# A change to a kernel

A Trainium2 kernel in raw Bass. Each change is traced through the code before it is run; then its result is given, and at the end why.

## The inputs

From the reference program:

~~~python
D_MODEL = 1024
BATCH = 1
SEQ = 512
DEPTH = 1
DEC_BATCH = 1
DEC_SEQ = 1024
PAST_LEN = 128
D_RWKV = 512
RWKV_HEAD = 64
RWKV_HEADS = D_RWKV // RWKV_HEAD
W_LORA = 32
A_LORA = 32
G_LORA = 96
GN_EPS = 64e-5
C_CONV = 512
CONV_W = 31
LN_EPS = 1e-5
N_BRANCHES = 2
N_EXPERTS = 16
D_FF_EXPERT = 1024
CAPACITY_FACTOR = 2
RMS_EPS = 1e-6
RWKV_COLS = 3 * D_RWKV + 2 * W_LORA + 2 * A_LORA + G_LORA
IN_COLS = RWKV_COLS + 2 * C_CONV + N_BRANCHES * D_MODEL
kernel_name = "hybrid_rwkv7_conformer_ec_moe_encoder"
_drawn_inputs = setup_inputs
def setup_inputs(seed: int = 0) -> dict:
    key = jax.random.key(seed)
    ks = jax.random.split(key, 32)
    L, D, E, F = DEPTH, D_MODEL, N_EXPERTS, D_FF_EXPERT
    f32 = jnp.float32
    nrm = lambda k, shape, s: jax.random.normal(k, shape, f32) * s
    return {
        "x_prompt": nrm(ks[0], (BATCH, SEQ, D), 1.0),
        "x_sample": nrm(ks[1], (DEC_BATCH, DEC_SEQ, D), 1.0),
        "norm_mix": 1.0 + nrm(ks[2], (L, D), 0.05),
        "w_in": nrm(ks[3], (L, D, IN_COLS), D ** -0.5),
        "shift_mu_prev": jax.random.uniform(ks[4], (L, RWKV_COLS), f32, 0.0, 0.5),
        "shift_mu_next": jax.random.uniform(ks[5], (L, RWKV_COLS), f32, 0.0, 0.5),
        "decay_w0": jax.random.uniform(ks[6], (L, 2, D_RWKV), f32, -5.0, -1.0),
        "decay_up": nrm(ks[7], (L, 2, W_LORA, D_RWKV), 0.1),
        "iclr_a0": nrm(ks[8], (L, 2, D_RWKV), 0.1),
        "iclr_up": nrm(ks[9], (L, 2, A_LORA, D_RWKV), 0.1),
        "gate_up": nrm(ks[10], (L, G_LORA, D_RWKV), G_LORA ** -0.5),
        "k_k": 0.85 + nrm(ks[11], (L, D_RWKV), 0.05),
        "k_a": 1.0 + nrm(ks[12], (L, D_RWKV), 0.05),
        "r_k": nrm(ks[13], (L, RWKV_HEADS, RWKV_HEAD), 0.1),
        "lnx_w": 1.0 + nrm(ks[14], (L, D_RWKV), 0.05),
        "lnx_b": nrm(ks[15], (L, D_RWKV), 0.02),
        "w_o_rwkv": nrm(ks[16], (L, D_RWKV, D), D_RWKV ** -0.5),
        "dw_kernel": nrm(ks[17], (L, CONV_W, C_CONV), CONV_W ** -0.5),
        "dw_bias": nrm(ks[18], (L, C_CONV), 0.02),
        "conv_ln_w": 1.0 + nrm(ks[19], (L, C_CONV), 0.05),
        "conv_ln_b": nrm(ks[20], (L, C_CONV), 0.02),
        "w_o_conv": nrm(ks[21], (L, C_CONV, D), C_CONV ** -0.5),
        "w_out": nrm(ks[22], (L, D, D), D ** -0.5),
        "norm_ffn": 1.0 + nrm(ks[23], (L, D), 0.05),
        "router_w": nrm(ks[24], (L, D, E), D ** -0.5),
        "router_b": nrm(ks[25], (L, E), 0.01),
        "exp_w_gate": nrm(ks[26], (L, E, D, F), D ** -0.5),
        "exp_w_up": nrm(ks[27], (L, E, D, F), D ** -0.5),
        "exp_w_down": nrm(ks[28], (L, E, F, D), F ** -0.5),
        "norm_final": 1.0 + nrm(ks[29], (D,), 0.05),
    }
def setup_inputs(seed=0):
    import zlib
    import numpy as np
    out = dict(_drawn_inputs(seed))
    spreads = {}
    factors = {'decay_up': 4.592,
     'iclr_a0': 3.725,
     'k_k': 3.644,
     'k_a': 2.898,
     'lnx_w': 3.434,
     'lnx_b': 7.835,
     'dw_bias': 4.051,
     'conv_ln_b': 5.72,
     'router_b': 25.484,
     'conv_ln_w': 3.485,
     'norm_ffn': 2.703}
    for name, (base, spread) in spreads.items():
        noise = np.random.default_rng([zlib.crc32(name.encode()), seed]).standard_normal(out[name].shape)
        drawn = base * np.exp(spread * noise) if base else spread * noise
        out[name] = __import__('jax').numpy.asarray(drawn.astype(out[name].dtype))
    for name, factor in factors.items():
        out[name] = (out[name] * factor).astype(out[name].dtype)
    return out
~~~

## The kernel

This version passes the check below. Parts that the changes do not touch are left out, as marked.

~~~python
import numpy as np
import concourse.bass as bass
from concourse import mybir
from contextlib import ExitStack
F32 = mybir.dt.float32
U32 = mybir.dt.uint32
F32R = mybir.dt.float32r
ALU = mybir.AluOpType
ACT = mybir.ActivationFunctionType
AXIS = mybir.AxisListType
P = 128
D = 1024
KD = D // P
# ... lines 14 to 16 left out
NB = T // BLK
DR = 512
HEADS, HD = 8, 64
HP = DR // P
# ... lines 21 to 24 left out
CT = CC // P
TAPS = 31
PAD = TAPS // 2
E = 16
FF = 1024
CAP = [2 * T_PROMPT // E, 2 * T_SAMPLE // E]
CH = 64
NCH = T // CH
# ... lines 33 to 54 left out
for _name, _n in (("mask_a", 4 * HD), ("mask_b", 4 * HD), ("mask_y", 2 * HD), ("level", 2 * HD),
                  ("own", 4), ("ident_pair", HD), ("eye", 16 * 16), ("keep", 2 * NCH)):
# ... lines 57 to 59 left out
def constants():
# ... lines 61 to 70 left out
    for d in range(2):
        after = t[:, None] > t[None, :] if d == 0 else t[:, None] < t[None, :]
# ... lines 73 to 75 left out
        keep = np.ones((P, NCH))
        keep[:, T_PROMPT // CH - 1 if d == 0 else T_PROMPT // CH] = 0
        put("keep", keep, d * NCH)
    for n, b in enumerate((16, 32)):
        row, col = t[:, None] // b, t[None, :] // b
        put("level", np.tile((row % 2 == 0) & (col == row + 1), (2, 1)), n * HD)
# ... lines 82 to 115 left out
    g.banks = ctx.enter_context(nc.psum_tensor("bank", [P, 8 * BLK], F32))
    g.bank = [g.banks[:, i * BLK:(i + 1) * BLK] for i in range(8)]
# ... lines 118 to 173 left out
def taps_at(s):
    for i, at in enumerate(GROUP_AT):
        n = s - at - 5
        if 0 <= n:
            first = [0, 3, 7, 11, 15, 19, 23, 27, 31] if i < CT - 1 else [0, 3, 7, 11, 15, 20, 26, 31]
            if n + 1 < len(first):
                return [(i, tap) for tap in range(first[n], first[n + 1])]
# ... lines 181 to 244 left out
def scan_front(nc, a, g):
# ... lines 246 to 254 left out
    bank = g.bank
# ... lines 256 to 291 left out
    def products(pe, d, j, first, second):
# ... lines 293 to 295 left out
        for hp in L4:
            for r in ROWS:
                if d == 0:
                    nc.tensor.matmul(bank[first][r, hp * P:(hp + 1) * P], KB[d][u][r, hp, 1, c],
                                     AR[d][u][r, hp, :, c], start=True, stop=True)
                else:
                    nc.tensor.matmul(bank[first][r, hp * P:hp * P + CH], KB[d][u][r, hp, 1, c],
# ... lines 303 to 371 left out
def project(nc, a, g, block, e):
    with ExitStack() as ctx:
# ... lines 374 to 427 left out
        bank = lambda t, b: g.bank[3 * (t % 2) + b]
# ... lines 429 to 549 left out
        def _(pe):
# ... lines 551 to 559 left out
            def first(t, b, k):
# ... lines 561 to 566 left out
            def part(t, b, ks):
                for k in ks:
                    if t == 0 and k % 2 == 0:
                        pe.wait_ge(h_split, 4 * b + k // 2 + 1)
                    mm = first(t, b, k)
# ... lines 572 to 1061 left out
MIX_TILES = 2 * KD
QT = BLK // P
def scan(nc, a, g, block, e):
    with ExitStack() as ctx:
# ... lines 1066 to 1109 left out
        bank = g.bank
# ... lines 1111 to 1524 left out
        def _(dve):
            tt = nc.vector.tensor_tensor
            ident = mk("ident_pair").unsqueeze(1).to_broadcast([P, HP, HD])
            def started():
                for d in DIRS:
                    for par, r in enumerate(ROWS):
                        keep = mk("keep", d * NCH, NCH)[r, :].unsqueeze(2).to_broadcast([HD, NCH, HP])
                        tt(decay[:, d, :, :, par], g.ends[r, d, :, :].rearrange("p h c -> p c h"), keep, ALU.mult)\
# ... lines 1533 to 1687 left out
def mixing(nc, a, g):
    SLOTS = MIX_TILES * NB
    SEG = 2 * E
    with ExitStack() as ctx:
# ... lines 1692 to 1720 left out
        top, top_p = sb("x_top", [48, CAP[1]]), sb("x_top_p", [48, CAP[0]])
        place, place_p = sb("x_place", [48, CAP[1]], U32), sb("x_place_p", [48, CAP[0]], U32)
        first, first_p = sb("x_first", [48, CAP[1]]), sb("x_first_p", [48, 2 * CAP[0]])
# ... lines 1724 to 1749 left out
        far_row = sem("x_far_row")
# ... lines 1751 to 1763 left out
        score_bank = g.bank[7]
# ... lines 1765 to 1774 left out
        squares_at = lambda j: (range(j - KD - 3, j - KD - 2) if KD + 3 <= j < MIX_TILES - 1 else
                                range(4, KD - 1) if j == MIX_TILES - 1 else ())
        with nc.Block() as block:
            @block.sync
            def _(sp):
                def load_w(s):
                    if s >= 2:
                        sp.wait_ge(w_split, s - 1)
                    sp.dma_start(w[s % 2], a["w_mix"][s % MIX_TILES, :, :]).then_inc(w_in[s % 2], 16)
# ... lines 1784 to 1826 left out
                for s in range(SLOTS):
                    n, j = divmod(s, MIX_TILES)
# ... lines 1829 to 1858 left out
            def _(pool):
# ... lines 1860 to 1882 left out
                def fetch_far():
                    pool.wait_ge(far_row, 1)
# ... lines 1885 to 1887 left out
                    pool.indirect_dma_start(g.tokens[1][:], None, g.h2_far, bass.IndirectOffsetOnAxis(ap=g.row[1][:], axis=0))\
                      .then_inc(g.fetched, 16)
                def fetch_near():
# ... lines 1891 to 1893 left out
                    pool.indirect_dma_start(g.tokens[0][:, 0:D // 2], None, g.h2.rearrange("t (x c) -> (t x) c", x=2),
                                            bass.IndirectOffsetOnAxis(ap=g.row[0][:], axis=0)).then_inc(g.fetched, 16)
# ... lines 1896 to 1902 left out
                pool.dma_start(norm[:], a["norms"][0:1, :].to_broadcast([P, D])).then_inc(c_in, 16)
                for i in range(CT):
                    conv_low(0, i)
                low(0)
                low(1)
                for s in range(SLOTS):
                    n, j = divmod(s, MIX_TILES)
                    if s + 1 < SLOTS and by_pool(s + 1):
                        if not by_pool(s):
                            pool.wait_ge(w_split, s + 1)
                        low(s + 1)
                    if n + 1 < NB:
                        if 3 <= j < 3 + QT:
                            both(n + 1, j - 3)
                        if 5 <= j < 5 + QT:
                            shift_extra(n + 1, j - 5)
                        if KD + 1 <= j < KD + 1 + QT:
                            weigh(n + 1, j - KD - 1)
                    else:
                        for o in squares_at(j):
                            if o >= 1:
                                fold_square(o)
                pool.wait_ge(c_in, 48)
                fetch_far()
                for q in range(QT):
                    x_norm(NB - 1, q)
                fetch_near()
            @block.tensor
            def _(pe):
                def gate_up(n, q):
                    pe.wait_ge(sg_in, 16 * (n + 1))
                    if n == 0 and q == 0:
                        pe.wait_ge(gup_in, 16)
                    if q >= 2:
                        pe.wait_ge(done, QT * n + q - 1)
                    elif n >= 2:
                        pe.wait_ge(*((x_copied, QT * (n - 1)) if q == 0 else (filled, n - 1)))
                    elif n == 1:
                        pe.wait_ge(done, QT * n - 1 + q)
                    nc.tensor.matmul(gate_bank(q)[:], sg[:, cols(q)], gup[:], start=True, stop=True).then_inc(gate, 1)
                def turn(n, q):
                    t = QT * n + q
                    pe.wait_ge(done, t + 1)
                    if q == 0 and n >= 2:
                        pe.wait_ge(x_copied, QT * (n - 1))
                    if t >= 1:
                        pe.wait_ge(y_split, t)
                    for hp in range(HP):
                        mm = nc.tensor.transpose(turn_bank[:, cols(hp)], ya[q][:, cols(hp)], g.c("ident"))
                    mm.then_inc(turned, 1)
                def mean(n):
                    pe.wait_ge(cv_in, 16 * n)
                    if n >= 2:
                        pe.wait_ge(lg_copied, n - 1)
                    for i in range(CT):
                        mm = nc.tensor.matmul(small_bank[:], g.c("ones"), cv[:, i, :], start=(i == 0),
                                              stop=(i == CT - 1))
                    mm.then_inc(c_mean, 1)
                def var(n):
                    pe.wait_ge(c_centred, CT * n)
                    for i in range(CT):
                        pe.wait_ge(c_squared, later(n, i) + 1)
                        mm = nc.tensor.matmul(small_bank[:], g.c("ones"), sq[i][:], start=(i == 0), stop=(i == CT - 1))
                    mm.then_inc(c_var, 1)
                def logits(n, half):
                    pe.wait_ge(x_done, KD * n + 4 * half + 4)
                    if half == 0:
                        pe.wait_ge(c_rooted, min(n + 1, NB - 1))
                        if n == NB - 1:
                            pe.wait_ge(lg_copied, NB - 1)
                    for group in range(4):
                        k = 4 * half + group
                        mm = nc.tensor.matmul(small_bank[2 * E * group:2 * E * group + 2 * E, :], rw_wide[:, k, :], xt[:, k, :],
                                              start=(half == 0), stop=(half == 1))
                    if half == 1:
                        mm.then_inc(scored, 1)
                def turn_logits(n):
                    pe.wait_ge(lg_copied, n + 1)
                    if n + 1 < NB:
                        pe.wait_ge(done, QT * (n + 2))
# ... lines 1983 to 1988 stand in the diff
                    mm.then_inc(lg_turned, 1)
                def turn_x(n, q):
                    pe.wait_ge(x_done, KD * (n + 1))
                    out = x_bank
                    if n == NB - 1:
                        out = end_bank(q)
                        pe.wait_ge(x_copied, QT * n + max(q - 1, 0))
                    elif q >= 1:
                        pe.wait_ge(x_copied, QT * n + q)
                    else:
                        pe.wait_ge(done, QT * (n + 2))
                        pe.wait_ge(y_split, QT * (n + 2))
                    for k in range(KD):
                        mm = nc.tensor.transpose(out[:, cols(k)], xt[:, k, cols(q)], g.c("ident"))
                    mm.then_inc(x_turned, 1)
                def sum_squares(last):
                    if last:
                        pe.wait_ge(x_tile_squared, KD)
                    else:
                        pe.wait_ge(x_folded, KD - 2)
                        pe.wait_ge(x_copied, QT * (NB - 1))
                    v = square_at(KD - 1) if last else sq[3]
                    for q in range(QT):
                        out = last_bank if last else sum_bank
                        mm = nc.tensor.matmul(out[:, q:q + 1], v[:, cols(q)], g.c("ones", 0, 1), start=True,
                                              stop=True)
                    mm.then_inc(x_summed, 1)
                def turn_aff(n):
                    pe.wait_ge(weighed, n + 1)
                    for q in range(QT):
                        mm = nc.tensor.transpose(score_bank[0:E, cols(q)], aff[:, q, :], g.c("ident"))
                    mm.then_inc(aff_t, 1)
                def turn_picks(n, best, where):
                    slots, r = CAP[n], slice(SEG * n, SEG * n + E)
                    pe.wait_ge(picked, 2 - n)
                    ident = g.c("ident", at=SEG * n, n=E, rows=r)
                    nc.tensor.transpose(score_bank[0:slots, 0:E], best[r, :], ident)
                    nc.tensor.transpose(score_bank[:, E:2 * E], where[r, :], ident).then_inc(picked_t, 1)
                def product(out, s, at, high, low, first, last, k):
                    c = slice(at * P, (at + 1) * P)
                    nc.tensor.matmul(out[:], w_high[s % 2][:, c], high[:, k, :], start=first, stop=False)
                    nc.tensor.matmul(out[:], w_high[s % 2][:, c], low[:, k, :], start=False, stop=False)
                    return nc.tensor.matmul(out[:], w_low[s % 2][:, c], high[:, k, :], start=False, stop=last)
                def branch_c(s, n, j):
                    pe.wait_ge(w_split, s + 1)
                    if j >= 2:
                        pe.wait_ge(ab_read, KD * n + j - 1)
                    elif n >= 1:
                        pe.wait_ge(x_done, KD * (n - 1) + (6, 8)[j])
                    for i in range(CT):
                        if j == 0:
                            pe.wait_ge(c_split, CT * n + i + 1)
                        mm = product(ab_bank(j)[1], s, HP + i, c_high, c_low, i == 0, i == CT - 1, i)
                    mm.then_inc(halves, 1)
                def branch_y(s, n, j):
                    if j == 0:
                        pe.wait_ge(y_split, QT * (n + 1))
                    for k in range(HP):
                        mm = product(ab_bank(j)[0], s, k, y_high, y_low, k == 0, k == HP - 1, k)
                    mm.then_inc(tiles, 1)
                def out(s, n, o):
                    pe.wait_ge(w_split, s + 1)
                    if o < 4:
                        pe.wait_ge(ab_read, KD * n + (7, 8)[o // 2])
                    else:
                        pe.wait_ge(x_done, KD * n + o - 3)
                    for k in range(KD):
                        if o == 0:
                            if k == KD - 1 and n + 1 < NB:
# ... lines 2058 to 2065 stand in the diff
                gate_up(0, 0)
                gate_up(0, 1)
                turn(0, 0)
                gate_up(0, 2)
                turn(0, 1)
                gate_up(0, 3)
                turn(0, 2)
                branch_c(0, 0, 0)
                turn(0, 3)
                branch_c(1, 0, 1)
                for s in range(SLOTS):
                    n, j = divmod(s, MIX_TILES)
                    more, back = n + 1 < NB, n >= 1
                    if j < KD:
                        if s >= 2:
                            branch_c(s, n, j)
                        branch_y(s, n, j)
                        if j == 0 and back:
                            logits(n - 1, 1)
                        if j < QT and back:
                            turn_x(n - 1, j)
                        if j == 1 and back:
                            turn_logits(n - 1)
                        if j == 2 and more:
                            mean(n + 1)
                        if j == 6 and back:
                            turn_aff(n - 1)
                        if j == 4 and more:
                            var(n + 1)
                    else:
                        o = j - KD
                        out(s, n, o)
                        if o == (4 if more else 6):
                            pe.wait_ge(rw_done, 2)
                            logits(n, 0)
                        if more:
                            if 3 <= o < 3 + QT:
                                turn(n + 1, o - 3)
# ... lines 2104 to 2109 stand in the diff
                turn_logits(n)
                turn_x(n, 0)
                turn_x(n, 1)
                turn_aff(n)
                turn_x(n, 2)
                turn_x(n, 3)
                turn_picks(0, top_p, first_p)
            @block.scalar
            def _(act):
                def high(s):
                    act.wait_ge(w_in[s % 2], 16 * (s // 2 + 1))
                    if s >= 2:
                        act.wait_ge(tiles, s - 1)
                    nc.scalar.activation(w_high[s % 2][:], w[s % 2], ACT.Copy).then_inc(w_high_done, 1)
                def mix_high(n, j):
                    i = KD * n + j
                    act.wait_ge(mixed, i + 1)
                    if n >= 1 and j == 0:
                        act.wait_ge(tiles, MIX_TILES * n)
                    nc.scalar.activation(m_high[:, j, :], ga[i % 3][:], ACT.Copy).then_inc(m_high_done, 1)
                def conv_squares(n):
                    for i in range(CT):
                        act.wait_ge(c_centred, later(n, i) + 1)
                        if n >= 2:
                            act.wait_ge(summed, QT * (n - 1))
                        nc.scalar.activation(sq[i][:], cv[:, i, :], ACT.Square).then_inc(c_squared, 1)
                def conv_root(n):
                    act.wait_ge(c_var, n)
                    nc.scalar.activation(cinv[:], small_bank[:], ACT.Sqrt, bias=g.c("eps", 2, 1), scale=1.0 / CC)\
                      .then_inc(c_rooted, 1)
                def conv_silu(n):
                    for i in range(CT):
                        act.wait_ge(c_normed, later(n, i) + 1)
                        nc.scalar.activation(cv[:, i, :], cv[:, i, :], ACT.Silu, bias=g.v("conv_ln_b", i),
                                             scale=g.v("conv_ln_w", i)).then_inc(c_silu, 1)
                def conv_high(n):
                    if n >= 1:
                        act.wait_ge(tiles, MIX_TILES * (n - 1) + KD)
                    for i in range(CT):
                        if n >= 1:
                            act.wait_ge(c_silu, later(n, i) + 1)
                        nc.scalar.activation(c_high[:, i, :], cv[:, i, :], ACT.Copy).then_inc(c_high_done, 1)
                def square(n, q):
                    act.wait_ge(centred, later(n, q) + 1)
                    act.wait_ge(c_var, n)
                    nc.scalar.activation(sq[q][:], ya[q][:], ACT.Square).then_inc(squared, 1)
                def root(n, q):
                    act.wait_ge(summed, later(n, q) + 1)
                    nc.scalar.activation(small[q][:, 2, :], small[q][:, 1, :], ACT.Sqrt, bias=g.c("eps", 1, 1),
                                         scale=1.0 / HD).then_inc(rooted, 1)
                def y_top(n, q):
                    act.wait_ge(turned, QT * n + q + 1)
                    if n >= 1 and q == 0:
                        act.wait_ge(tiles, MIX_TILES * (n - 1) + KD)
                    nc.scalar.activation(y_high[:, :, cols(q)], turn_bank.rearrange("p (h c) -> p h c", c=P), ACT.Copy)\
                      .then_inc(y_high_done, 1)
                def logits_out(n):
                    act.wait_ge(scored, n + 1)
                    nc.scalar.activation(lgt[:], small_bank[:], ACT.Copy).then_inc(lg_copied, 1)
                def x_square(n, q):
                    t = QT * n + q
                    act.wait_ge(x_turned, t + 1)
                    if n >= 1 and q == 0:
                        act.wait_ge(weighed, n)
                    if t >= 2:
                        act.wait_ge(h_stored[q % 2], 16 * (t // 2))
                    nc.scalar.activation(h[q % 2][:], x_bank, ACT.Square, accum_out=rs[:, 0, q:q + 1]).then_inc(x_squared, 1)
                def x_copy(n, q):
                    t = QT * n + q
                    act.wait_ge(x_squared, t + 1)
                    if t >= 2:
                        act.wait_ge(x_stored[q % 2], 16 * (t // 2))
                        act.wait_ge(h_done, t - 1)
                    nc.scalar.activation(x[q % 2][:], x_bank, ACT.Copy).then_inc(x_copied, 1)
                def x_root(n, q):
                    act.wait_ge(x_squared, QT * n + q + 1)
                    nc.scalar.activation(rs[:, 1, q:q + 1], rs[:, 0, q:q + 1], ACT.Sqrt, bias=g.c("eps", 0, 1),
                                         scale=1.0 / D).then_inc(x_rooted, 1)
                def tile_square(o):
                    n = NB - 1
# ... lines 2190 to 2231 left out
                for s in range(SLOTS):
                    n, j = divmod(s, MIX_TILES)
# ... lines 2234 to 2279 left out
                act.wait_ge(tiles, MIX_TILES * (NB - 1) + KD)
                nc.scalar.activation(g.first_high[:], g.ahead[0][:], ACT.Copy).then_inc(g.w_high_done, 1)
            @block.vector
            def _(dve):
                ch = Chain(dve, dve_step)
                tt, ts, stt = nc.vector.tensor_tensor, nc.vector.tensor_scalar, nc.vector.scalar_tensor_tensor
                def mix(n, j):
# ... lines 2287 to 2291 left out
                    dve.wait_ge(tiles, MIX_TILES * n + j + 1)
# ... lines 2293 to 2303 left out
                def add_x(n, o):
                    i = KD * n + o
                    dve.wait_ge(tiles, MIX_TILES * n + KD + o + 1)
# ... lines 2307 to 2370 left out
                def soften(n):
# ... lines 2372 to 2374 left out
                    ch.link(tt(lg[:], score_bank[:, 0:QT * E].rearrange("p (q e) -> p q e", e=E), per(2), ALU.mult))
# ... lines 2376 to 2383 left out
                def fill(n):
                    dve.wait_ge(aff_t, n + 1)
                    if n < NB - 1:
                        ins = nc.vector.tensor_copy((score[tail, :], score[lead, :])[n], score_bank[0:E, :])
                    else:
                        half = BLK // 2
                        nc.vector.tensor_copy(score_p[lead, :], score_bank[0:E, 0:half])
                        ins = nc.vector.tensor_copy(score_p[tail, :], score_bank[0:E, half:BLK])
# ... lines 2392 to 2397 left out
                def join(best, where, first, pick, rest, diff, here, far, width):
                    back = slice(None, None, -1)
                    slots = where.shape[1]
                    twice = lambda v: v.unsqueeze(1).to_broadcast([E, first.shape[1] // slots, slots])
                    places = first[here, :].rearrange("p (x c) -> p x c", c=slots)
                    ch.link(nc.vector.tensor_copy(first[pairs, 0:slots], where[pairs, :]))
                    ch.link(nc.vector.tensor_copy(rest[here, :], best[far, :]))
                    ch.link(tt(pick[here, :], best[here, :], rest[here, back], ALU.is_ge))
                    ch.link(tt(best[here, :], best[here, :], rest[here, back], ALU.max))
                    ch.link(nc.vector.tensor_copy(rest[here, :], first[far, 0:slots]))
                    ch.link(stt(diff[here, :], rest[here, back], float(width), first[here, 0:slots], ALU.add, ALU.subtract))
                    ch.link(tt(diff[here, :], diff[here, :], pick[here, :], ALU.mult))
                    stt(places, twice(rest[here, back]), float(width), twice(diff[here, :]), ALU.add, ALU.subtract)\
                        .then_inc(picked, 1)
                def keep(n):
                    dve.wait_ge(picked_t, 2 - n)
                    r = slice(0, CAP[n])
                    if n == 0:
                        ts(g.pair[:], score_bank[:, E:2 * E], 2.0, g.c("pair_sum", HD, 1), ALU.mult, ALU.add)
                    nc.vector.tensor_copy(g.gate[r, n, :], score_bank[r, 0:E])
                    ts(g.index[r, n, :], score_bank[r, E:2 * E], float(T_PROMPT * n), None, ALU.add).then_inc(kept, 1)
                pairs, lead, tail = slice(0, 48), slice(0, E), slice(SEG, SEG + E)
                dve.wait_ge(g.s_const, 32)
                finish(0, 0)
                finish(0, 1)
                for q in range(2, QT):
                    y_rest(0, q - 2)
                    finish(0, q)
                y_rest(0, 2)
                y_rest(0, 3)
                dve.wait_ge(c_in, 48)
                ch.link(nc.vector.memset(rw_wide[:], 0.0))
                tt(rw_wide[:, :, 0:E], rw[:], g.vec[:, VEC["norm_ffn"][0]:VEC["norm_ffn"][0] + KD].unsqueeze(2)
                   .to_broadcast([P, KD, E]), ALU.mult).then_inc(rw_done, 1)
                nc.vector.tensor_reduce(add_groups[:], g.c("ident").rearrange("p (g e) -> p e g", g=4)[:, 0:E, :], AXIS.X,
                                        ALU.add).then_inc(rw_done, 1)
                nc.vector.memset(score[:], -1.0)
                ch.link(nc.vector.memset(score_p[:], -1.0))
                for s in range(SLOTS):
                    n, j = divmod(s, MIX_TILES)
                    more, back = n + 1 < NB, n >= 1
                    if j == 0 and back:
                        add_x(n - 1, KD - 1)
                    elif 1 <= j <= KD:
                        mix(n, j - 1)
                    elif j > KD:
                        add_x(n, j - KD - 1)
                    if s >= 1 and s + 1 < SLOTS and not by_pool(s + 1):
                        low(s + 1)
                    if 1 <= j <= KD:
                        mix_low(n, j - 1)
                    if back:
                        if 1 <= j < 1 + QT:
                            x_invert(n - 1, j - 1)
                            x_norm(n - 1, j - 1)
                        if j == 4:
                            soften(n - 1)
                        if j == 5:
                            weights(n - 1)
                        if j == 7:
                            fill(n - 1)
                    if more:
                        if j == 3:
                            conv_centre(n + 1)
                        if j == 5:
                            conv_invert(n + 1)
                        if j in (6, 7):
                            conv_normalise(n + 1, 2 * (j - 6), 2 * (j - 6) + 2)
                        if 4 <= j < 4 + QT:
                            add_bonus(n + 1, j - 4)
                        at = j - KD
                        if 4 <= at < 4 + QT:
                            y_rest(n + 1, at - 4)
                        if 1 <= at <= QT:
                            variance(n + 1, at - 1)
                        if 0 <= at < QT:
                            centre(n + 1, at)
                        if 1 <= at <= QT:
                            normalise(n + 1, at - 1)
                        if 2 <= at < 2 + QT:
                            finish(n + 1, at - 2)
                        if at in (6, 7):
                            for i in range(2):
                                conv_low(n + 1, 2 * (at - 6) + i)
                    elif j >= KD:
                        rounds = range(3 * (j - KD), min(3 * (j - KD) + 3, CAP[1] // 8))
                        dve.wait_ge(filled, n)
                        for m in rounds:
# ... lines 2486 to 2497 stand in the diff
                fill(n)
                dve.wait_ge(filled, NB)
                for m in range(CAP[0] // 8):
                    pick_eight(score_p, top_p, place_p, pairs, m)
                join(top_p, place_p, first_p, pick_p, rest_p, diff_p, lead, tail, BLK // 2)
                keep(0)
                dve.wait_ge(kept, 2)
                nc.vector.tensor_copy(g.row[0][:], g.pair[:, 0:1]).then_inc(g.rows_ready, 1)
def experts(nc, a, g):
    SLOTS = CAP[0] + CAP[1]
    UNITS, RING = 12, 6
    with ExitStack() as ctx:
        sb = lambda name, shape, dt=F32: ctx.enter_context(nc.sbuf_tensor(name, shape, dt))
        sem = nc.alloc_semaphore
        w = g.ahead + [sb(f"e_w{n}", [P, 2048]) for n in range(len(g.ahead), RING)]
        w_high = [g.first_high] + [sb(f"e_w_high{n}", [P, 2048], F32R) for n in range(1, RING)]
        w_low = [sb(f"e_w_low{n}", [P, 2048], F32R) for n in range(RING)]
        xe = g.tokens
        tokens_p = xe[0][:, 0:D // 2]
        h2_halves = g.h2.rearrange("t (x c) -> (t x) c", x=2)
        xt = sb("e_xt", [P, KD, 2, SLOTS], F32R)
        hid_parts = sb("e_hid_parts", [P, KD, 2 * SLOTS], F32R)
        fold = sb("e_fold", [CAP[0], D])
        hid = [sb(f"e_hid{j}", [P, SLOTS]) for j in range(2)]
        sums = [sb(f"e_sums{j}", [P, 2, SLOTS]) for j in range(2)]
        act_ = [sb(f"e_act{j}", [P, SLOTS]) for j in range(2)]
        ye = [sb(f"e_y{n}", [CAP[n], D]) for n in range(2)]
        row = g.row
        last_row = [sb(f"e_last_row{n}", [CAP[n], 1], U32) for n in range(2)]
        put = [sb(f"e_put{n}", [CAP[n], 1], U32) for n in range(2)]
        wt = [sb(f"e_wt{n}", [CAP[n], 1]) for n in range(2)]
        w_in = g.w_ahead + [sem(f"e_w_in{n}") for n in range(len(g.ahead), RING)]
        turned, x_high, x_split = (sem(f"e_{n}") for n in ("turned", "x_high", "x_split"))
        rows_ready, fetched, w_high_done, w_split = g.rows_ready, g.fetched, g.w_high_done, sem("e_w_split")
        up_done, copied, summed, silu_done, hid_done, hid_high_done, hid_split = (
            sem(f"e_{n}") for n in ("up_done", "copied", "summed", "silu_done", "hid_done", "hid_high_done", "hid_split"))
        down_done, scaled, added, weights_ready, folded, joined = (
            sem(f"e_{n}") for n in ("down_done", "scaled", "added", "weights_ready", "folded", "joined"))
        FT = FF // P
        NT, LAST = T // P, E - 1
        x_out = [w[t // 2][:, (t % 2) * D:(t % 2 + 1) * D] for t in range(NT)]
        norm, junk = sb("e_norm", [P, D]), sb("e_junk", [P, D])
        stats = sb("e_stats", [P, NT + 2, 4])
        x_in, norm_in, gathered, stored, put_out = (
            [sem(f"e_x_in{t}") for t in range(NT)], sem("e_norm_in"), sem("e_gathered"), sem("e_stored"), sem("e_put_out"))
        squared, rooted, inverted, normed = (sem(f"e_{n}") for n in ("squared", "rooted", "inverted", "normed"))
        merged, row_squared, row_rooted, row_inverted, row_normed = (
            sem(f"e_{n}") for n in ("merged", "row_squared", "row_rooted", "row_inverted", "row_normed"))
        def upcoming(e, n):
            return (e, n) if n < UNITS else (e + 1, n - UNITS)
        with nc.Block() as block:
            @block.sync
            def _(sp):
                def load(e):
                    for n in range(UNITS):
                        if not isinstance(e, int) or n >= RING:
                            apart(sp, g, w_split, e * UNITS + (n - RING + 1))
                        if isinstance(e, int) and e == 0 and n < 2:
                            continue
                        if isinstance(e, int) and e == 0 and n == 2:
                            sp.wait_ge(fetched, 32)
                        sp.dma_start(w[n % RING][:], a["ew"][e, n, :, :]).then_inc(w_in[n % RING], 16)
                repeat(sp, E, load)
                sp.dma_start(norm[:], a["norms"][1:2, :].to_broadcast([P, D])).then_inc(norm_in, 16)
                sp.wait_ge(added, LAST * 32)
                for t in range(NT):
                    if t % 2 == 0:
                        sp.wait_ge(w_split, LAST * UNITS + RING + t // 2 + 1)
                    sp.dma_start(x_out[t], g.xacc[t * P:(t + 1) * P, :]).then_inc(x_in[t], 16)
                for t in range(NT):
                    sp.wait_ge(normed, t + 1)
                    sp.dma_start(a["out"][t * P:(t + 1) * P, :], x_out[t]).then_inc(stored, 16)
                sp.wait_ge(stored, 16 * NT)
                sp.wait_ge(put_out, 32)
            @block.gpsimd
            def _(pool):
                def fetch(e):
                    apart(pool, g, rows_ready, e + 1)
                    apart(pool, g, turned, 4 * e)
                    pool.indirect_dma_start(tokens_p, None, h2_halves, bass.IndirectOffsetOnAxis(ap=row[0][:], axis=0))\
                      .then_inc(fetched, 16)
                    pool.indirect_dma_start(xe[1][:], None, g.h2_far, bass.IndirectOffsetOnAxis(ap=row[1][:], axis=0))\
# ... lines 2580 to 2603 left out
            def _(pe):
                def product(out, left, right, first, last):
                    nc.tensor.matmul(out, left[0], right[0], start=first, stop=False)
# ... lines 2607 to 2766 left out
            def _(dve):
                tt = nc.vector.tensor_tensor
                def rows(e):
                    dve.wait_ge(fetched, e * 32)
                    nc.vector.tensor_copy(row[0][:], g.pair[:, bass.ds(e, 1)])
                    nc.vector.tensor_copy(row[1][:], g.far[:, bass.ds(e, 1)]).then_inc(rows_ready, 1)
# ... lines 2773 to 2886 left out
def encoder(nc, a):
# ... lines 2888 to 2891 left out
    with ExitStack() as ctx:
        allocate(nc, ctx, g)
        with ExitStack() as mix:
            keep = lambda name, shape: ctx.enter_context(nc.sbuf_tensor(name, shape, F32))
            g.ends = keep("ends", [P, 2, HP, NCH])
            g.bonus = keep("bonus", [P, T // P, HEADS])
            def share_tiles():
                g.gate = ctx.enter_context(nc.sbuf_tensor("gate", [P, 2, E], F32, side="right"))
                g.index = ctx.enter_context(nc.sbuf_tensor("index", [P, 2, E], U32, side="right"))
                g.far = ctx.enter_context(nc.sbuf_tensor("far", [P, E], U32, side="right"))
# ... lines 2902 to 2919 left out
            g.ahead = [keep(f"ahead{n}", [P, 2048]) for n in range(2)]
            g.tokens = [keep(f"tokens{n}", [P, D]) for n in range(2)]
            g.first_high = ctx.enter_context(nc.sbuf_tensor("first_high", [P, 2048], F32R))
            g.row = [ctx.enter_context(nc.sbuf_tensor(f"row{n}", [P, 1], U32)) for n in range(2)]
            g.rows_ready, g.fetched, g.w_high_done = (
                ctx.enter_context(nc.semaphore(n)) for n in ("rows_ready", "fetched", "w_high_done"))
# ... lines 2926 to 2983 left out
~~~

## The check

Each version is built for the chip and then run in the instruction-level simulator with its race detector on. The run must end, and the outputs must be finite and agree with the reference within bounds. A version can fail by a data race, a semaphore race, a deadlock, NaN or inf, wrong values, a read of memory that it has not written, or a refusal by the build. The simulator fills memory that was never written with NaN and refuses most reads of bytes that still belong to an earlier tile.

## Change 1, to the kernel above

~~~diff
--- before.py
+++ after.py
@@ -1983,6 +1983,7 @@
                     else:
                         pe.wait_ge(filled, n)
                         pe.wait_ge(kept, 1)
+                        pe.wait_ge(far_row, 1)
                     for q in range(QT):
                         mm = nc.tensor.matmul(score_bank[:, q * E:(q + 1) * E], lgt[:, cols(q)], add_groups[:],
                                               start=True, stop=True)
@@ -2058,8 +2059,6 @@
                                 for q in range(2):
                                     gate_up(n + 1, q)
                             pe.wait_ge(m_split, KD * n + k + 1)
-                        if o == KD - 1 and k == KD // 2 and n == NB - 1:
-                            turn_picks(1, top, first)
                         mm = product(out_bank(o), s, k, m_high, m_low, k == 0, k == KD - 1, k)
                     mm.then_inc(tiles, 1)
                 pe.wait_ge(g.s_const, 32)
@@ -2104,6 +2103,7 @@
                             if o in (3, 4):
                                 gate_up(n + 1, o - 1)
                 n = NB - 1
+                turn_picks(1, top, first)
                 sum_squares(False)
                 logits(n, 1)
                 sum_squares(True)
@@ -2486,12 +2486,11 @@
                             pick_eight(score, top, place, pairs, m)
                         if j == MIX_TILES - 2:
                             join(top, place, first, pick, rest, diff, tail, lead, BLK)
-                        if j == MIX_TILES - 1:
-                            keep(1)
-                            nc.vector.tensor_copy(g.far[:], score_bank[:, E:2 * E])
-                            nc.vector.tensor_copy(g.row[1][:], score_bank[:, E:E + 1]).then_inc(far_row, 1)
                 n = NB - 1
                 add_x(n, KD - 1)
+                keep(1)
+                nc.vector.tensor_copy(g.far[:], score_bank[:, E:2 * E])
+                nc.vector.tensor_copy(g.row[1][:], score_bank[:, E:E + 1]).then_inc(far_row, 1)
                 inverts()
                 soften(n)
                 weights(n)
~~~

### Trace

1. The hunks in order.
   - `turn_logits`, last-block branch: PE gains `pe.wait_ge(far_row, 1)` before the matmuls into `score_bank` (`g.bank[7]`).
   - `out`: the call `turn_picks(1, top, first)` at `o == KD - 1`, `k == KD // 2`, `n == NB - 1` goes away.
   - After the PE slot loop: `turn_picks(1, top, first)` now precedes `sum_squares(False)`.
   - DVE: `keep(1)` and the copies to `g.far` and `g.row[1]` (increment of `far_row`) leave slot `j == MIX_TILES - 1` and follow `add_x(n, KD - 1)`.

2. Does the move close a wait cycle? The DVE tail is now `add_x(n, 7)`, then `keep(1)`. `add_x` waits `tiles >= MIX_TILES*n + KD + 7 + 1`, that is 16n+16, the last `out` product. That product previously contained `turn_picks(1)`; now it waits only on `w_split` and `x_done`. For o = 7 it wants `x_done >= KD*n + 4`, supplied by earlier `add_x` calls. So `tiles` reaches 16n+16 without anything from `keep(1)`.

3. `turn_picks(1)` waits `picked >= 2 - 1 = 1`. The increment is the last instruction of `join(top, ...)`, at `j == MIX_TILES - 2`, j = 14. In DVE order this lies before slot 15 and before `add_x(n, 7)`. PE reaches the call after its last `out`, and DVE reaches `join` needing from PE only `tiles` for `add_x(n, 5)` at j = 14. The wait is met.

4. `keep(1)` waits `picked_t >= 2 - 1 = 1`, incremented by the second transpose of `turn_picks(1)`. PE issues it right after the loop, ahead of `sum_squares(False)`. No PE instruction between the last product and that transpose waits on DVE work after `add_x`. Would DVE then be stuck before `inverts()`? No, `keep(1)` completes.

5. What of slot 15 on DVE, which lost these lines? `rounds` for j = 15 is range(21, min(24, CAP[1]//8)). CAP[1] = 2*1024/16 = 128, so the limit is 16 and the range is empty; rounds end at j = 13 (15..15). `top` and `first` are final at j = 14.

6. Readers of bank 7: `turn_picks(1)` writes columns 0:E and E:2E; `keep(1)` reads them, then `g.far` and `g.row[1]` copies read E:2E. The next PE write there is `turn_logits(n)`, whose columns 0:64 overlap. Formerly the wait `kept >= 1` was the printed guard: `kept` increments on the `ts` of `keep(1)`, which precedes the two copies. Could the matmul collide with the `row[1]` copy? The added `far_row >= 1` wait sits on the last copy. VectorE's queue is strict FIFO in the Trainium skill's PSUM page, and each engine update fires on completion, so the last copy's completion covers the earlier readers.

7. The last other users of bank 7 before `turn_picks(1)`: `turn_aff(n - 1)` wrote it at j = 6 and `fill(n - 1)` read it. DVE waits `filled >= n` before rounds, and `picked >= 1` follows, so the transposes come after that read. Does `sum_squares`, now next, share the bank? `sum_bank` and `last_bank` are defined in omitted lines; before the change `turn_picks(1)` data stayed live through `sum_squares` only if `keep(1)` lagged. `sum_squares(False)` waits `x_folded >= KD - 2` and `x_copied >= QT*(NB-1)`, neither covering `keep(1)`. If `sum_bank` were in bank 7 it would race. The name `score_bank` alone denotes bank 7 among printed lines, and the rest cannot be read.

8. Does the tail cycle through `inverts()`? Its body is omitted; it presumably consumes `sum_squares` results, which PE issues after `turn_picks(1)` without needing DVE beyond `add_x`: `logits(n, 1)` wants `x_done >= KD*n + 8`, from `add_x(n, 7)`, issued before `keep(1)`. `sum_squares(True)` wants `x_tile_squared`, from the scalar side. `turn_logits(n)` wants `lg_copied`, `filled >= n`, `kept` and `far_row`; all arrive before `inverts()`. `soften(n)` then reads the logits.

9. The Pool side: `fetch_far` waits `far_row >= 1` after its slot loop, then gathers via `g.row[1]`, and after it `x_norm` and `fetch_near`. It starts later. Could DVE before `far_row` need Pool's `x_norm`? Pool's `fold_square` calls lie in its slot loop, ahead of `fetch_far`. The moved DVE lines need none of the later Pool work. `far_row` is a counter with one increment and waits at 1 from Pool and now PE; no clear is printed. `far_row` is created in the same `mixing` scope, so the name resolves in `_(pe)`.

10. `keep(0)` later waits `picked_t >= 2` and `kept` ends at 2, unchanged. Values are the same since `top` and `first` are not rewritten in between. The riskiest access is `turn_logits(n)` overwriting bank 7, closed by `pe.wait_ge(far_row, 1)`. The forecast is a pass, with the hidden sum banks as the remaining doubt.

Verdict before the run: it passes the check (chance of passing: 85 in 100).

### Result

The version passed the check.

## Why change 1 passed

A near version failed with a data race:

~~~text
PsumBankConflict: PSUM bank conflict (core 0): PE WRITE(bank) and the earlier DVE READ(bank) both use PSUM bank 7, partitions 0-31, and nothing orders them: the earlier instruction is DVE instruction #1322 and engine PE is only synchronized with DVE instructions through #1320.
Prior Instruction I-19109 : DVE TensorCopy out=[dt.uint32@row1_set:[[1, 128], [1, 1]]] in=[dt.float32@bank_set+3600:[[4096, 128], [1, 1]]]  update:S[x_far_row]++1
[cut]
~~~

From that version to this one:

~~~diff
--- before.py
+++ after.py
@@ -1984,4 +1984,5 @@
                         pe.wait_ge(filled, n)
                         pe.wait_ge(kept, 1)
+                        pe.wait_ge(far_row, 1)
                     for q in range(QT):
                         mm = nc.tensor.matmul(score_bank[:, q * E:(q + 1) * E], lgt[:, cols(q)], add_groups[:],
~~~

The weak point is bank 7 between DVE's last read and PE's next write. `keep(1)` increments `kept` on its `ts`; the copies to `g.far` and `g.row[1]` follow and also read `score_bank`. `turn_logits(n)` then writes columns 0:64, over the E:2E they read. So `kept >= 1` leaves two reads uncovered.

In the original kernel these copies stood before `add_x(n, KD - 1)`. `logits(n, 1)` waits `x_done >= KD*n + 8`, which by its count that `add_x` supplies (the increment is in lines left out), so PE reached `turn_logits` after the copies. The change puts `add_x` first and loses that cover. `pe.wait_ge(far_row, 1)`, on the last copy, replaces it; VectorE's strict FIFO (the Trainium skill's PSUM page) brings in the earlier reads.

The near version lacks only that wait. Its message names the DVE copy to `row1_set`, reading at `bank_set+3600` (7*512 + 16, column E of bank 7), #1322, with PE synchronized through #1320. That fits `ts`, `g.far`, `g.row[1]` as #1320 to #1322. The PE instruction is not printed; it is likely the `turn_logits` matmul. The deciding rule comes from message and skill page: two engines on one bank and quadrant need an order. No deadlock arises, because `add_x(n, KD - 1)` needs nothing from `keep(1)`.

On a chip. No chip run of this version is shown, and a pass in the simulator leaves that open.

The trace in hindsight. The forecast was right. Step 6 decided it: `kept` precedes the two copies and the `far_row` wait covers the last one. The same step is false in "Formerly the wait `kept >= 1` was the printed guard": for the copies the former guard was `x_done >= KD*n + 8` in `logits(n, 1)`, since `add_x(n, KD - 1)` came after them.

The counts 16n+16, the empty range(21, 16), CAP[1] = 128 and columns 0:64 recount correctly. Step 7 left the location of `sum_bank` and `last_bank` open, and step 8 guessed at the body of `inverts()`; those lines are left out. Step 8 is also too strong in "all arrive before `inverts()`": `kept` and `far_row` precede it in DVE's order, but `lg_copied` for the last block comes from ScalarE after `logits(n, 1)`, and no printed line orders that before `inverts()`. The pass shows no conflict or hang from them in the simulator.

To carry over. When reads of a PSUM bank move behind an instruction whose semaphore had ordered them before another engine's write, check that something still orders the last read before that write, for example a wait on that read or on a later compute instruction of the reading engine; a wait on an earlier one such as `kept` alone does not.
